# A change to a kernel

A Trainium2 kernel in raw Bass. Each change is traced through the code before it is run; then its result is given, and at the end why.

## The inputs

From the reference program:

~~~python
D_MODEL = 1024
BATCH = 1
SEQ = 512
DEPTH = 2
N_MIXERS = 2
N_NSA_LAYERS = (DEPTH + 1) // 2
N_RG_LAYERS = DEPTH // 2
EPS = 1e-6
NSA_HEADS = 16
NSA_GROUPS = 4
NSA_HPG = NSA_HEADS // NSA_GROUPS
HEAD_DIM = 64
CMP_STRIDE = 16
CMP_BLOCK = 2 * CMP_STRIDE
CMP_HIDDEN = 256
SEL_BLOCK = 64
SEL_TOP_N = 8
WINDOW = 512
Q_BLOCK = 128
N_BRANCH = 3
Q_DIM = NSA_HEADS * HEAD_DIM
KV_DIM = NSA_GROUPS * HEAD_DIM
NSA_IN = Q_DIM + 6 * KV_DIM + N_BRANCH * NSA_HEADS
RNN_WIDTH = 1408
RNN_BLOCKS = 16
RNN_BLOCK_W = RNN_WIDTH // RNN_BLOCKS
CONV_WIDTH = 4
RG_C = 8.0
FFN_HIDDEN = ((8 * D_MODEL // 3 + 255) // 256) * 256
N_ATTN_LAYERS = (DEPTH + 1) // 2
N_RWKV_LAYERS = DEPTH // 2
DA_HEADS = 8
DA_HEAD_DIM = D_MODEL // (2 * DA_HEADS)
DA_QBLOCK = 128
RMS_EPS = 1e-5
RW_HEAD = 64
RW_HEADS = D_MODEL // RW_HEAD
RW_DECAY_LORA = max(32, int(round(1.8 * D_MODEL ** 0.5 / 32)) * 32)
RW_AAA_LORA = max(32, int(round(1.8 * D_MODEL ** 0.5 / 32)) * 32)
RW_GN_EPS = 64e-5
def setup_inputs(seed=0):
    out = dict(first_inputs(seed))
    for name, value in second_inputs(seed + 1).items():
        if name != "x":
            out[name + "_2"] = value
    return out
def setup_inputs(seed=0):
    import zlib
    import numpy as np
    out = dict(_drawn_inputs(seed))
    spreads = {}
    factors = {'nsa_cmp_pos': 3.14,
     'nsa_q_gain': 5.862,
     'nsa_k_gain': 5.378,
     'rg_b_a': 8.0,
     'rg_b_x': 8.0,
     'attn_subln_g_2': 6.655,
     'rw_w1_2': 8.0,
     'rw_w2_2': 8.0,
     'rw_a0_2': 5.053,
     'rw_k_k_2': 7.627,
     'rw_k_a_2': 5.778,
     'rw_lnx_g_2': 21.73,
     'rw_lnx_b_2': 25.229,
     'moe_rg_b_2': 4.776,
     'moe_re_b_2': 6.945}
    for name, (base, spread) in spreads.items():
        noise = np.random.default_rng([zlib.crc32(name.encode()), seed]).standard_normal(out[name].shape)
        drawn = base * np.exp(spread * noise) if base else spread * noise
        out[name] = __import__('jax').numpy.asarray(drawn.astype(out[name].dtype))
    for name, factor in factors.items():
        out[name] = (out[name] * factor).astype(out[name].dtype)
    return out
~~~

## The kernel

This version passes the check below. Parts that the changes do not touch are left out, as marked.

~~~python
import math
from contextlib import ExitStack
import concourse.bass as bass
from concourse import mybir
F32 = mybir.dt.float32
F32R = mybir.dt.float32r
BF16 = mybir.dt.bfloat16
I32 = mybir.dt.int32
U32 = mybir.dt.uint32
P = 128
SEQ = 512
D = 1024
KD = D // P
TC = SEQ // P
HD = 64
FFN = 2816
RNN = 1408
RB = 16
RW = RNN // RB
KR = RNN // P
# ... lines 21 to 28 left out
        self.eng, self.sem, self.n, self.base = eng, sem, 0, None
    def link(self, ins):
        self.n += 1
        ins.then_inc(self.sem, 1)
        self.eng.wait_ge(self.sem, self.n if self.base is None else self.base + self.n)
        return ins
    def round(self, it, links):
        self.start, self.links = self.n, links
        self.base = it * links
# ... lines 38 to 41 left out
        self.base = None
# ... lines 43 to 63 left out
    def __init__(self, B, name, st, kt, cols, loads, tile=None):
# ... lines 65 to 70 left out
def dense(B, name, n, tiles, kt, kp, width, loads, x, act_body=None, dve_body=None, unrolled=False, xhi=None, xlo=None, is_split=False, pool_body=None, dve_head=None, norm=None, early=None, sp_tail=None, slots=None):
    nc, ACT, ALU = B.nc, B.ACT, B.ALU
    with ExitStack() as st:
# ... lines 74 to 82 left out
        ps = st.enter_context(nc.psum_tensor(name + "_ps", [P, 2 * tiles, SEQ], F32))
# ... lines 84 to 111 left out
        def _(pe):
            def products(i, slot, r):
# ... lines 114 to 121 left out
                for o, k in order:
                    cols = slice(o * width, (o + 1) * width)
# ... lines 124 to 210 left out
        last = B.nc.tensor.matmul(out[c * 32:(c + 1) * 32, 0:P], B.ones_d[:, 0:32], src[:, c * P:(c + 1) * P], start=(k == 0), stop=(k == KD - 1))
# ... lines 212 to 214 left out
        last = B.nc.tensor.matmul(out[:, c * P:(c + 1) * P], B.ident[:, 32 * c:32 * c + 1].broadcast_to([P, P]), rows, start=True, stop=True)
    return last
class RmsModulate:
    def __init__(self, B, name, st, gain, layer, part, scaled, rstd, summed_early=False):
        nc = B.nc
        self.summed_early = summed_early
        self.B, self.gain, self.layer, self.part, self.t, self.rstd = B, gain, layer, part, scaled, rstd
        self.coef = st.enter_context(nc.sbuf_tensor(name + "_coef", [P, KD], F32))
        self.ps = st.enter_context(nc.psum_tensor(name + "_ps", [P, SEQ], F32))
        self.act_squared, self.dve_squared = B.sem(name + "_act_squared"), B.sem(name + "_dve_squared")
        self.summed, self.rooted, self.coef_ready, self.inverted, self.spreaded, self.scaled = (B.sem(f"{name}_{s}") for s in (
            "summed", "rooted", "coef_ready", "inverted", "spreaded", "scaled"))
# ... lines 227 to 229 left out
        B = self.B
# ... lines 231 to 233 left out
        B = self.B
# ... lines 235 to 237 left out
        B = self.B
# ... lines 239 to 245 left out
    def spread(self, pe):
# ... lines 247 to 249 left out
        B = self.B
# ... lines 251 to 253 left out
        B = self.B
# ... lines 255 to 257 left out
        B, ALU = self.B, self.B.ALU
        B.nc.vector.scalar_tensor_tensor(out=self.coef[:], in0=B.modT[:, self.layer, self.part + 1], scalar=1.0,
                                         in1=B.cols(self.gain, self.layer * KD, KD), op0=ALU.add, op1=ALU.mult).then_inc(self.coef_ready, 1)
# ... lines 261 to 267 left out
        B, ALU = self.B, self.B.ALU
        B.nc.vector.scalar_tensor_tensor(out=self.t[:, k], in0=B.xT[:, k], scalar=self.coef[:, k:k + 1], in1=self.ps[:],
                                         op0=ALU.mult, op1=ALU.mult).then_inc(self.scaled, 1)
    def remainder(self, k, xlo, xhi):
        B, ALU = self.B, self.B.ALU
        return B.nc.vector.scalar_tensor_tensor(out=xlo, in0=self.t[:, k], scalar=B.modT[:, self.layer, self.part, k:k + 1],
                                                in1=xhi.bitcast(F32), op0=ALU.add, op1=ALU.subtract)
def constants(B, norm, early):
    nc, A = B.nc, B.A
    ACT, ALU = B.ACT, B.ALU
    with ExitStack() as st:
        ps = st.enter_context(nc.psum_tensor("c_ps", [P, 7, 512], F32))
        xrow = st.enter_context(nc.sbuf_tensor("c_xrow", [P, TC, D], F32))
        vrow = st.enter_context(nc.sbuf_tensor("c_vrow", [P, NV, P], F32))
        modw = st.enter_context(nc.sbuf_tensor("c_modw", [P, KD, 2 * D], F32))
        modrow = st.enter_context(nc.sbuf_tensor("c_modrow", [P, 512], F32))
        m_loaded = [B.sem(f"c_m_loaded{k}") for k in range(KD)]
        cond_ready, m_summed, m_rowed, m_turned, vec_ready = (B.sem("c_" + s) for s in ("cond_ready", "m_summed", "m_rowed", "m_turned", "vec_ready"))
# ... lines 286 to 288 left out
        B.cmp_mask = st.enter_context(nc.sbuf_tensor("c_cmp_mask", [P, TC, 32], F32))
        B.router_loaded = nc.alloc_semaphore("router_loaded")
        B.y_dram = nc.dram_tensor("expert_rows", (ROOM * BLK, D), F32, kind="Internal").ap()
        pool_chain, turned, taken, masks_zero = B.sem("c_pool_chain"), B.sem("c_turned"), B.sem("c_taken"), B.sem("c_masks_zero")
        block = st.enter_context(nc.Block())
        B.vec = {}
# ... lines 295 to 306 left out
        def _(sp):
# ... lines 308 to 310 left out
            sp.wait_ge(m_loaded[KD - 1], 16)
            early.load(sp)
        @block.vector
        def _(dve):
            nc.vector.memset(vrow[:], 0.0).then_inc(masks_zero, 1)
            nc.vector.memset(B.ones_d[:], 1.0 / D).then_inc(ones_ready, 1)
# ... lines 317 to 323 left out
            for u in range(4):
                dve.wait_ge(turned, u + 1)
                for q in range(2):
                    nc.vector.tensor_copy(B.xT[:, 2 * u + q], ps[:, (2 * u + q) % 4]).then_inc(taken, 1)
            dve.wait_ge(turned, 5)
# ... lines 329 to 331 left out
            dve.wait_ge(m_turned, 1)
            nc.vector.tensor_tensor(B.modT[:, 0, 0:2].rearrange("p a (h j) -> p (a h) j", j=4),
                                    psR.rearrange("p (j t x) -> p t j x", t=4, x=32)[:, :, :, 0],
                                    B.cols("ada_b", 0, 2 * KD).rearrange("p (t j) -> p t j", j=4), ALU.add)
        @block.scalar
        def _(act):
            act.dma_start(xrow[:], A["x"].rearrange("b (c p) d -> p (b c) d", p=P)).then_inc(x_loaded, 16)
            w = A["ada_w"][0].rearrange("(k p) n -> p k n", p=P)
            for k in range(KD):
                if k == 2:
                    act.wait_ge(v_loaded, 16 * len(dmas))
                act.dma_start(modw[:, k], w[:, k, 0:2 * D]).then_inc(m_loaded[k], 16)
            act.wait_ge(vec_ready, 1)
            nc.scalar.activation(B.cond[:], B.cols("c"), ACT.Silu).then_inc(cond_ready, 1)
# ... lines 346 to 348 left out
            act.wait_ge(m_summed, 1)
            nc.scalar.activation(modrow[:], psM, ACT.Copy).then_inc(m_rowed, 1)
        @block.gpsimd
        def _(pool):
            chain = Chain(pool, pool_chain)
            chain.link(nc.gpsimd.memset(B.ident[:], 0.0))
            chain.link(nc.gpsimd.affine_select(out=B.ident[:], in_=B.ident[:], compare_op=ALU.not_equal, fill=1.0,
# ... lines 356 to 363 stand in the diff
                                               base=-31, pattern=[[P, TC], [-16, 32]], channel_multiplier=1))
            nc.gpsimd.tensor_copy(B.ident_b[:], B.ident[:])
            nc.gpsimd.tensor_copy(B.causal_b[:], B.causal[:])
            nc.gpsimd.tensor_copy(B.cmp_mask_b[:], B.cmp_mask[:])
            for h in range(2):
# ... lines 369 to 376 stand in the diff
                                 (B.br[:, layer, 0:GROUPS], A["moe_rg_b_2"][layer:layer + 1, :]),
                                 (B.br[:, layer, GROUPS:], A["moe_re_b_2"][layer:layer + 1, :])):
                    pool.dma_start(dst, src).then_inc(B.router_loaded, 16)
        @block.tensor
        def _(pe):
            pe.wait_ge(x_loaded, 16)
            pe.wait_ge(pool_chain, 2)
            for u in range(4):
                if u >= 2:
                    pe.wait_ge(taken, 2 * (u - 1))
                for q in range(2):
                    k = 2 * u + q
                    for c in range(TC):
                        last = nc.tensor.transpose(ps[:, k % 4, c * P:(c + 1) * P], xrow[:, c, k * P:(k + 1) * P], B.ident[:])
                last.then_inc(turned, 1)
            pe.wait_ge(v_loaded, 16 * len(dmas))
            for tile in range(NV):
                last = nc.tensor.transpose(ps[:, 4 + tile // 4, (tile % 4) * P:(tile % 4 + 1) * P], vrow[:, tile, :], B.ident[:])
            last.then_inc(turned, 1)
            pe.wait_ge(cond_ready, 1)
            pe.wait_ge(ones_ready, 1)
            for k in range(KD):
                pe.wait_ge(m_loaded[k], 16)
# ... lines 400 to 404 left out
            last.then_inc(m_summed, 1)
            norm.spread(pe)
            pe.wait_ge(taken, KD)
            pe.wait_ge(m_rowed, 1)
            for j in range(4):
                last = nc.tensor.transpose(psR[:, j * P:(j + 1) * P], modrow[:, j * P:(j + 1) * P], B.ident[:])
            last.then_inc(m_turned, 1)
def add_mixed(B, layer, part, tiles=2):
# ... lines 413 to 419 left out
def ffn(B, layer):
    nc, A, ACT, ALU = B.nc, B.A, B.ACT, B.ALU
# ... lines 422 to 424 left out
    with ExitStack() as st:
        with ExitStack() as s2:
            normed = s2.enter_context(nc.sbuf_tensor(f"ffn{layer}_normed", [P, KD, SEQ], F32))
# ... lines 428 to 433 left out
        with ExitStack() as s2:
# ... lines 435 to 437 left out
            gated = s2.enter_context(nc.sbuf_tensor(f"ffn{layer}_silu", [P, 2, SEQ], F32))
# ... lines 439 to 458 left out
def nsa(B):
    nc, A, ACT, ALU = B.nc, B.A, B.ACT, B.ALU
# ... lines 461 to 471 left out
    with ExitStack() as st:
# ... lines 473 to 501 left out
        with ExitStack() as s2:
# ... lines 503 to 512 left out
            heads = s2.enter_context(nc.sbuf_tensor("cp_heads", [24, 12, P], F32R))
# ... lines 514 to 526 left out
            psO = s2.enter_context(nc.psum_tensor("cp_psO", [P, SEQ], F32))
# ... lines 528 to 534 left out
            turned, v_taken, squared, summed, rooted, root_inverted, q_scaled, inverted = (B.sem("cp_" + s) for s in (
                "turned", "v_taken", "squared", "summed", "rooted", "root_inverted", "q_scaled", "inverted"))
            gate_hi, gate_lo, gate_sums, gate_done, gated = (B.sem("cp_" + s) for s in ("gate_hi", "gate_lo", "gate_sums", "gate_done", "gated"))
            hidden, activated, w2_doubled, keys_made, keys_squared, keys_summed, keys_rooted, keys_taken, values_made = (B.sem("cp_" + s) for s in (
                "hidden", "activated", "w2_doubled", "keys_made", "keys_squared", "keys_summed", "keys_rooted", "keys_taken", "values_made"))
            spread, scaled, heads_ready, r_hi = (B.sem("cp_" + s) for s in ("spread", "scaled", "heads_ready", "r_hi"))
# ... lines 541 to 546 left out
            def _(pe):
# ... lines 548 to 582 left out
                for u in range(12):
                    pe.wait_ge(squared, u + 1)
                    nc.tensor.matmul(psS[0:24], B.half_in[:, u], sq[:, u % 4], start=(u == 0), stop=(u == 11)).then_inc(summed, 1)
# ... lines 586 to 590 left out
                pe.wait_ge(heads_ready, 1)
# ... lines 592 to 598 left out
                last.then_inc(gated, 1)
# ... lines 600 to 622 left out
            @block.scalar
            def _(act):
                def square(u):
# ... lines 626 to 632 stand in the diff
                    act.wait_ge(turned, v + 1)
                    nc.scalar.activation(vnat[:, :, v], turn[v].rearrange("p (c d) -> p c d", d=P), ACT.Copy).then_inc(v_taken, 1)
                for u in range(4, 12):
                    act.wait_ge(summed, u - 3)
                    square(u)
                act.wait_ge(summed, 12)
                nc.scalar.activation(rstd[:], psS[0:24], ACT.Sqrt, bias=B.eps_rms[0:24, 0:1]).then_inc(rooted, 1)
                act.wait_ge(gate_sums, 1)
                nc.scalar.activation(gT[:], psT[0:48], ACT.Sigmoid).then_inc(gate_done, 1)
                act.wait_ge(q_scaled, 1)
                nc.scalar.activation(rhi[:], rstd[:], ACT.Copy).then_inc(r_hi, 1)
                act.wait_ge(hidden, 1)
                nc.scalar.activation(hid[:], psR[0][:, :, 0:4 * NC], ACT.Silu).then_inc(activated, 1)
                act.wait_ge(gated, 1)
                for a in range(2):
                    for h in range(2):
                        nc.scalar.activation(gates[:, :, 4 * a:4 * a + 4, h], psG[:, :, (2 * a + h) * 12:(2 * a + h + 1) * 12].rearrange("p c (n b) -> p c n b", b=3), ACT.Copy)
# ... lines 650 to 652 left out
                nc.scalar.activation(ksq[:], psN, ACT.Sqrt, bias=B.eps_rms[:, 0:1]).then_inc(keys_rooted, 1)
# ... lines 654 to 659 left out
            def _(dve):
                chain = Chain(dve, chain_sem)
                def build_rows(v):
# ... lines 663 to 669 left out
                    if v == 0:
                        dve.wait_ge(turned, 4)
# ... lines 672 to 675 left out
                def scale(u):
                    t = HEADED[u]
                    dve.wait_ge(spread, u + 1)
# ... lines 679 to 704 left out
                for h in range(2):
                    half = slice(h * HD, (h + 1) * HD)
                    by_group = lambda T: T.rearrange("p (a h c) -> p a h c", a=2, h=2)[:, :, h]
                    last = nc.vector.scalar_tensor_tensor(out=kcz[half, :, h, 0:NC], in0=by_group(psO[half, 0:4 * NC]), scalar=B.cols("k_gain", 0, 1)[half],
# ... lines 709 to 721 left out
        dense(B, "nsa_out", 4, 2, KD, P, P, out_loads, None, dve_body=add_mixed(B, 0, 2), xhi=ohi, xlo=olo, is_split=True, early=early)
def nsa_attention(B, projT, kz, kcz, vnat, vcz, gates, ohi, olo, early):
    nc, A, ACT, ALU = B.nc, B.A, B.ACT, B.ALU
# ... lines 725 to 732 stand in the diff
        prob = sb("prob", [P, 2, 2, SEQ])
        probT = sb("probT", [P, 2, 2, SEQ])
        negm = sb("negm", [P, 2, 2])
        sums = sb("sums", [P, 2, 2])
        inv = sb("inv", [P, 2, 2])
# ... lines 738 to 740 left out
        modw = sb("modw", [P, KD, D])
        modrow = sb("modrow", [P, 256])
        psS = st.enter_context(nc.psum_tensor("na_psS", [P, 2, 2, SEQ], F32))
        psT = st.enter_context(nc.psum_tensor("na_psT", [P, 2, SEQ], F32))
        psO = st.enter_context(nc.psum_tensor("na_psO", [P, SEQ], F32))
        psC = st.enter_context(nc.psum_tensor("na_psC", [P, SEQ], F32))
        scored, maxed, exped, inverted, normed, turned = (B.sem("na_" + s) for s in ("scored", "maxed", "exped", "inverted", "normed", "turned"))
        taken = [B.sem(f"na_taken{h}") for h in range(2)]
        valued, hi_taken, out_taken = (B.sem("na_" + s) for s in ("valued", "hi_taken", "out_taken"))
        c_scored, c_shifted, c_exped, c_weighed, c_normed, c_turned, c_taken, c_valued, chain_sem = (
            B.sem("na_c_" + s) for s in ("scored", "shifted", "exped", "weighed", "normed", "turned", "taken", "valued", "chain"))
        m_loaded, m_summed, m_rowed, m_turned, m_added = (B.sem("na_m_" + s) for s in ("loaded", "summed", "rowed", "turned", "added"))
# ... lines 753 to 756 left out
        def _(sp):
            early.load(sp)
            for r, (layer, part) in enumerate(PARTS):
                if r:
                    sp.wait_ge(m_summed, r)
                sp.dma_start(modw[:], A["ada_w"][layer].rearrange("(k p) n -> p k n", p=P)[:, :, part * D:(part + 1) * D]).then_inc(m_loaded, 16)
        @block.tensor
        def _(pe):
# ... lines 765 to 815 left out
            def modulation_rows(r):
                pe.wait_ge(m_loaded, 16 * (r + 1))
                if r:
                    pe.wait_ge(m_added, r)
                for k in range(KD):
                    for t in range(4):
                        last = nc.tensor.matmul(psC[t * 32:(t + 1) * 32, 0:256], B.cond[:, k:k + 1].broadcast_to([P, 32]), modw[:, k, t * 256:(t + 1) * 256],
                                                start=(k == 0), stop=(k == KD - 1))
                last.then_inc(m_summed, 1)
            def turn_modulation(r):
                pe.wait_ge(m_rowed, r + 1)
                for c in range(2):
                    last = nc.tensor.transpose(psC[:, 256 + c * P:256 + (c + 1) * P], modrow[:, c * P:(c + 1) * P], B.ident[:])
                last.then_inc(m_turned, 1)
# ... lines 830 to 832 left out
            for u in range(U):
# ... lines 834 to 842 left out
                    turn_blocks(it)
                if l == 2:
                    value_blocks(it)
                    if rounds_of[it] > 0:
# ... lines 847 to 856 stand in the diff
            chain = Chain(dve, chain_sem)
            V = nc.vector
            wide = lambda ap: ap.unsqueeze(3).broadcast_to([P, 2, TC, 32])
            def top(v):
# ... lines 861 to 877 left out
            def invert(u):
                dve.wait_ge(exped, 2 * (u + 1))
                V.reciprocal(inv[:, u % 2], sums[:, u % 2]).then_inc(inverted, 1)
            def add_modulation(r):
                layer, part = PARTS[r]
                by_tile = lambda ap: ap.rearrange("p (t c) -> p t c", c=2)
                dve.wait_ge(m_turned, r + 1)
                V.tensor_tensor(by_tile(B.modT[:, layer, part]), turned_c.rearrange("p (c t j) -> p t c j", c=2, t=4)[:, :, :, 0],
                                by_tile(B.cols("ada_b", (layer * 6 + part) * KD, KD)), ALU.add).then_inc(m_added, 1)
# ... lines 887 to 889 left out
            for u in range(U):
# ... lines 891 to 901 left out
                dve.wait_ge(turned, 2 * (u + 1))
# ... lines 903 to 905 left out
                    V.tensor_tensor(olo[:, it - 1], psO[:], ohi[:, it - 1].bitcast(F32), ALU.subtract).then_inc(out_taken, 1)
                if l == 1:
                    dve.wait_ge(c_turned, it + 1)
# ... lines 909 to 916 stand in the diff
        def _(act):
            def exps(v):
                it, i, b = UNITS[v]
                act.wait_ge(maxed, v + 1)
                if v >= 2:
                    act.wait_ge(turned, 2 * (v - 1))
                for h in range(2):
                    nc.scalar.activation(prob[:, v % 2, h, 0:(i + 1) * P], psS[:, v % 2, h, 0:(i + 1) * P], ACT.Exp,
                                         bias=negm[:, v % 2, h:h + 1], accum_out=sums[:, v % 2, h:h + 1]).then_inc(exped, 1)
# ... lines 926 to 928 left out
            def take_rows(r):
                act.wait_ge(m_summed, r + 1)
                nc.scalar.activation(modrow[:], psC[:, 0:256], ACT.Copy).then_inc(m_rowed, 1)
            def take_out(it):
                act.wait_ge(valued, 8 * (it + 1))
                nc.scalar.activation(ohi[:, it], psO[:], ACT.Copy).then_inc(hi_taken, 1)
# ... lines 935 to 937 left out
            for u in range(U):
# ... lines 939 to 942 left out
                act.wait_ge(turned, 2 * u + 1)
                nc.scalar.activation(probT[:, u % 2, 0, 0:(i + 1) * P], psT[:, 0, 0:(i + 1) * P], ACT.Copy).then_inc(taken[0], 1)
                if l == 0 and it:
                    take_out(it - 1)
                if u + 2 < U:
                    if l == 6:
                        exps_of_blocks(it + 1)
# ... lines 950 to 957 stand in the diff
            for u in range(U):
                it, i, b = UNITS[u]
                pool.wait_ge(inverted, u + 1)
                for h in range(2):
                    part = prob[:, u % 2, h, 0:(i + 1) * P]
                    last = nc.gpsimd.tensor_scalar(part, part, inv[:, u % 2, h:h + 1], gates[:, i, it, h, 1 + b:2 + b], ALU.mult, ALU.mult)
                last.then_inc(normed, 1)
                if u % 8 == 0:
                    pool.wait_ge(c_weighed, it + 1)
                    nc.gpsimd.tensor_tensor(pc[:], pc[:], cs[:, 3].unsqueeze(3).broadcast_to([P, 2, TC, 32]), ALU.mult).then_inc(c_normed, 1)
def rg_lru(B):
    nc, A, ACT, ALU = B.nc, B.A, B.ACT, B.ALU
# ... lines 970 to 972 left out
    GROUP = 3
    with ExitStack() as st:
        yhi = st.enter_context(nc.sbuf_tensor("rg_yhi", [P, KR, SEQ], F32R))
        ylo = st.enter_context(nc.sbuf_tensor("rg_ylo", [P, KR, SEQ], F32R))
# ... lines 977 to 981 left out
        conv = scope.enter_context(nc.sbuf_tensor("rg_conv", [P, KR, SEQ], F32))
        inner = scope.enter_context(nc.sbuf_tensor("rg_inner", [P, 2, SEQ], F32))
# ... lines 984 to 986 left out
        band = scope.enter_context(nc.sbuf_tensor("rg_band", [P, 2, (3 * KR - 2) * P], F32))
# ... lines 988 to 999 left out
        tanhed, gelued, convolved, conv_chain, cubed, band_zeroed, band_loaded = (
            B.sem("rg_" + s) for s in ("tanhed", "gelued", "convolved", "conv_chain", "cubed", "band_zeroed", "band_loaded"))
# ... lines 1002 to 1004 left out
        def gelu_product(dve, i):
            dve.wait_ge(tanhed, i + 1)
            nc.vector.scalar_tensor_tensor(out=gT[:, i], in0=inner[:, i % 2], scalar=1.0, in1=gT[:, i], op0=ALU.add, op1=ALU.mult).then_inc(gelued, 1)
        def take(i, slot, ps):
# ... lines 1009 to 1012 left out
            if i >= 2:
                act.wait_ge(gelued, i - 1)
# ... lines 1015 to 1020 left out
        def convolve(dve, i, slot, ps):
            def link(k, ins):
                ins.then_inc(conv_chain, 1)
                dve.wait_ge(conv_chain, i * 4 + (k + 2))
# ... lines 1025 to 1030 left out
            nc.vector.scalar_tensor_tensor(out=conv[:, i], in0=tap(3), scalar=B.cols("rg_conv_w", i + 3 * KR, 1), in1=conv[:, i], op0=ALU.mult, op1=ALU.add).then_inc(convolved, 1)
            link(3, nc.vector.tensor_scalar(inner[:, slot], inner[:, slot], 0.044715, 1.0, ALU.mult, ALU.add))
            nc.vector.tensor_tensor(inner[:, slot], inner[:, slot], gT[:, i], ALU.mult).then_inc(cubed, 1)
        def load_band(pool):
            nc.gpsimd.memset(band[:], 0.0).then_inc(band_zeroed, 1)
            pool.wait_ge(band_zeroed, 1)
            for g, name in enumerate(("rg_w_a", "rg_w_x")):
                for n, t, at, end in pieces:
                    c = band_at(t, t) + n * RW - t * P
                    pool.dma_start(band[at - t * P:end - t * P, g, c:c + RW], A[name][0, n, at - n * RW:end - n * RW, :]).then_inc(band_loaded, 16)
# ... lines 1041 to 1043 left out
        dense(B, "rg_in", KR, 2, KD, P, P,
              lambda w, i: [(w[:, :, 0:P], w_in[:, :, i * P:(i + 1) * P]),
                            (w[:, :, P:2 * P], w_in[:, :, i * P + RNN:(i + 1) * P + RNN])],
              None, act_body=take, dve_body=convolve, xhi=xhi, xlo=xlo, unrolled=True, norm=RmsModulate(B, "n1_1", x_scope, "norm1_g", 1, 0, gT[:, 0:KD], conv[:, KR - 1]), pool_body=load_band, dve_head=pad, slots=(came[:].rearrange("p (k n) -> p k n", k=KD), in_second[:]))
        x_scope.close()
        with ExitStack() as s2:
            sb = lambda name, shape: s2.enter_context(nc.sbuf_tensor("rga_" + name, shape, F32))
            a = sb("a", [P, 2 * GROUP, SEQ])
            th = sb("th", [P, 2 * GROUP, SEQ])
# ... lines 1053 to 1059 stand in the diff
                "products", "decayed", "squared", "widened", "rooted", "scanned", "y_ready", "y_split"))
            groups = [range(0, 3), range(3, 6), range(6, 9), range(9, KR)]
            block = s2.enter_context(nc.Block())
            SL = 2 * GROUP
# ... lines 1064 to 1080 stand in the diff
                act.wait_ge(lam_ready, 1)
                nc.scalar.activation(t[:, 2], t[:, 1], ACT.Exp, scale=-1.0).then_inc(lam_exp, 1)
                act.wait_ge(decay_ready, 1)
                def finish(group):
                    for j in group:
                        nc.scalar.activation(a[:, j % SL], a[:, j % SL], ACT.Exp, scale=decay[:, 1, j:j + 1]).then_inc(decayed, 1)
                    for j in group:
                        act.wait_ge(widened, j + 1)
                        nc.scalar.activation(th[:, j % SL], th[:, j % SL], ACT.Sqrt).then_inc(rooted, 1)
                def split(group):
                    for j in group:
                        act.wait_ge(y_ready, j + 1)
                        nc.scalar.activation(yhi[:, j], conv[:, j], ACT.Copy).then_inc(y_split, 1)
                for m, group in enumerate(groups):
                    for j in group:
# ... lines 1096 to 1112 stand in the diff
                for group in groups:
                    for j in group:
                        pool.wait_ge(gated, 2 * j + 2)
                        pool.wait_ge(multiplied, min(2 * (j + 2), 2 * KR))
                        nc.gpsimd.tensor_tensor(conv[:, j], ig[:, j % GROUP], conv[:, j], ALU.mult).then_inc(products, 1)
                    for j in group:
# ... lines 1119 to 1121 left out
                        nc.gpsimd.tensor_tensor(q[:, j % 2], a[:, j % SL], a[:, j % SL], ALU.mult).then_inc(squared, 1)
            @block.vector
            def _(dve):
                chain = Chain(dve, chain_sem)
                lam = B.cols("rg_lam")
                chain.link(nc.vector.tensor_scalar(t[:, 0], lam, -1.0, None, ALU.mult))
                nc.vector.tensor_tensor(t[:, 1], t[:, 0], lam, ALU.max).then_inc(lam_ready, 1)
                gelu_product(dve, KR - 1)
# ... lines 1130 to 1141 left out
                def split(group):
                    for j in group:
                        dve.wait_ge(y_split, j + 1)
                        nc.vector.tensor_tensor(ylo[:, j], conv[:, j], yhi[:, j].bitcast(F32), ALU.subtract)
                for m, group in enumerate(groups):
                    if m:
                        split(groups[m - 1])
                    for j in group:
                        dve.wait_ge(squared, j + 1)
                        nc.vector.scalar_tensor_tensor(out=th[:, j % SL], in0=q[:, j % 2], scalar=1.0, in1=th[:, j % SL], op0=ALU.add, op1=ALU.mult).then_inc(widened, 1)
                    for j in group:
                        dve.wait_ge(rooted, j + 1)
                        dve.wait_ge(products, j + 1)
                        chain.link(nc.vector.tensor_tensor(conv[:, j], conv[:, j], th[:, j % SL], ALU.mult))
                        nc.vector.tensor_tensor_scan(conv[:, j], a[:, j % SL], conv[:, j], 0.0, ALU.mult, ALU.add).then_inc(scanned, 1)
                        dve.wait_ge(scanned, j + 1)
# ... lines 1158 to 1163 stand in the diff
ALPHA = (2 * 2) ** 0.25
def add_deepnorm(B):
    nc, ALU = B.nc, B.ALU
# ... lines 1167 to 1170 left out
class LayerNorm:
    def __init__(self, B, name, gain, bias, layer, sq, rows, sums, squares):
        self.B, self.gain, self.bias, self.layer = B, gain, bias, layer
        self.sq, self.mean, self.rstd, self.sums, self.squares = sq, rows[:, 0:P], rows[:, P:2 * P], sums, squares
        self.summed, self.mean_taken, self.averaged, self.centred, self.squared, self.varied = (B.sem(f"{name}_{s}") for s in (
            "summed", "mean_taken", "averaged", "centred", "squared", "varied"))
        self.rooted, self.inverted, self.spreaded, self.scaled, self.normed = (B.sem(f"{name}_{s}") for s in (
            "rooted", "inverted", "spreaded", "scaled", "normed"))
    def sum(self, pe):
        B = self.B
        for k in range(KD):
            last = sum_by_chunk(B, self.sums, B.xT[:, k], k)
        last.then_inc(self.summed, 1)
# ... lines 1184 to 1189 left out
    def spread(self, pe):
        pe.wait_ge(self.inverted, 1)
        spread_chunks(self.B, self.squares, self.rstd).then_inc(self.spreaded, 1)
    def square(self, act):
        B, nc, ACT = self.B, self.B.nc, self.B.ACT
        act.wait_ge(self.summed, 1)
        nc.scalar.activation(self.mean, self.sums[:, 0:P], ACT.Copy).then_inc(self.mean_taken, 1)
# ... lines 1197 to 1199 left out
    def root(self, act):
        B, nc, ACT = self.B, self.B.nc, self.B.ACT
        act.wait_ge(self.varied, 1)
        nc.scalar.activation(self.rstd, self.squares[:, 0:P], ACT.Sqrt, bias=B.eps_ln[:, 0:1]).then_inc(self.rooted, 1)
    def affine(self, act):
        B, nc, ACT = self.B, self.B.nc, self.B.ACT
        for k in range(KD):
            act.wait_ge(self.scaled, k + 1)
            nc.scalar.activation(B.xT[:, k], B.xT[:, k], ACT.Identity, bias=B.cols(self.bias, self.layer * KD + k, 1),
                                 scale=B.cols(self.gain, self.layer * KD + k, 1)).then_inc(self.normed, 1)
    def centre(self, dve):
        B, nc, ALU = self.B, self.B.nc, self.B.ALU
# ... lines 1212 to 1218 left out
        B, nc, ALU = self.B, self.B.nc, self.B.ALU
# ... lines 1220 to 1223 left out
def diff_attention(B):
    nc, A, ACT, ALU = B.nc, B.A, B.ACT, B.ALU
# ... lines 1226 to 1229 left out
    N = KD * TC
    LAST = TC - 1
    with ExitStack() as st:
# ... lines 1233 to 1236 left out
        with ExitStack() as s2:
# ... lines 1238 to 1249 left out
            psO = s2.enter_context(nc.psum_tensor("da_psO", [P, TC, P], F32))
            psV = s2.enter_context(nc.psum_tensor("da_psV", [P, TC, P], F32))
            scored, maxed, exped, combined, turned, taken, valued, o_taken, squared, v_turned, v_taken = (B.sem("da_" + x) for x in (
                "scored", "maxed", "exped", "combined", "turned", "taken", "valued", "o_taken", "squared", "v_turned", "v_taken"))
            summed, varied, rooted, scaled, o_turned, hi_taken, lo_taken, lam_prod, lam_summed, lam_exp, chain_sem = (B.sem("da_" + x) for x in (
# ... lines 1255 to 1336 left out
            def _(act):
                def exps(v):
# ... lines 1339 to 1341 left out
                    for c in range(2):
                        nc.scalar.activation(prob[:, v % 2, c, 0:keys(v)], psS[:, v % 2, c, 0:keys(v)], ACT.Exp,
                                             bias=negm[:, v % 2, c:c + 1], accum_out=sums[:, c, v:v + 1]).then_inc(exped, 1)
# ... lines 1345 to 1462 left out
BLK = 32
MAXB = EXPERTS + 2 * SEQ // BLK
ROOM = MAXB + 4
UNITS = 10
PARTS = 3
def norm_moe(B, layer, gain, bias):
    nc, A, ACT, ALU = B.nc, B.A, B.ACT, B.ALU
    N = f"moe{layer}_"
# ... lines 1471 to 1473 left out
    KH = HID // P
    with ExitStack() as st:
        sb = lambda s, name, shape, dt=F32: s.enter_context(nc.sbuf_tensor(N + name, shape, dt))
# ... lines 1477 to 1480 left out
        with ExitStack() as s2:
# ... lines 1482 to 1488 left out
            before = sb(s2, "before", [P, P])
# ... lines 1490 to 1511 left out
            gated, h = (scratch[:, c:c + P].rearrange("p (a n) -> p a n", a=2) for c in (KD * BLK + P, KD * BLK + 2 * P))
# ... lines 1513 to 1515 left out
            ps = s2.enter_context(nc.psum_tensor(N + "ps", [P, 8, 512], F32))
# ... lines 1517 to 1521 left out
            summed, mean_taken, averaged, centred, squared, varied, rooted, inverted, spreaded = (B.sem(N + s) for s in (
# ... lines 1523 to 1567 left out
            def _(pool):
# ... lines 1569 to 1572 left out
                chain.link(nc.gpsimd.affine_select(out=before[:], in_=before[:], compare_op=ALU.is_ge, fill=1.0, base=0,
                                                   pattern=[[-1, P]], channel_multiplier=1))
# ... lines 1575 to 1592 left out
            def _(pe):
# ... lines 1594 to 1637 left out
                def expert_block(b, e):
                    pe.wait_ge(x_ready, b + 2)
                    for a in range(2):
                        for k in range(KD):
                            cols = ring[:, (PARTS * e + k // KH) % UNITS, k % KH].rearrange("p (g a m j i) -> p a j g m i", g=2, a=2, m=2, j=4)[:, a]
# ... lines 1643 to 1812 left out
        with ExitStack() as s2:
# ... lines 1814 to 1816 left out
            weighed, summed, turned = (B.sem(N + "c_" + s) for s in ("weighed", "summed", "turned"))
# ... lines 1818 to 1843 left out
def combine_and_store(B, N, y_dram, dest, gate):
    nc, ACT, ALU = B.nc, B.ACT, B.ALU
    with ExitStack() as st:
        sb = lambda name, shape: st.enter_context(nc.sbuf_tensor(N + "e_" + name, shape, F32))
        yg, xr, sq, done = sb("yg", [P, 2, TC, D]), sb("xr", [P, TC, D]), sb("sq", [P, D]), sb("done", [P, TC, D])
        gain, bias = sb("gain", [P, D]), sb("bias", [P, D])
        total, less, spare, root, rstd, shift = (sb(x, [P, TC]) for x in ("total", "less", "spare", "root", "rstd", "shift"))
        ps = st.enter_context(nc.psum_tensor(N + "e_ps", [P, 8, 512], F32))
        got = [[B.sem(f"{N}e_got{k}{c}") for c in range(TC)] for k in range(2)]
        rows_loaded, turned, x_taken, joined, summed, centre_ready, squared, rooted, inverted, normed, gained, finished, stored = (
# ... lines 1854 to 1933 left out
def rwkv_operands(B, AR, K, Bt, Vn, bonus, scale, l_dram, xt_dram, x_dram):
    nc, A, ACT, ALU = B.nc, B.A, B.ACT, B.ALU
    At, R, S = AR[:, 0], AR[:, 1], AR[:, 1]
# ... lines 1937 to 1942 left out
    with ExitStack() as st:
        sb = lambda s, name, shape, dt=F32: s.enter_context(nc.sbuf_tensor("ro_" + name, shape, dt))
# ... lines 1945 to 1964 left out
        inv = sb(st, "inv", [16, SEQ])
        ps = st.enter_context(nc.psum_tensor("ro_ps", [P, 8, SEQ], F32))
        proj, psO, psB, psV = ps[:, 0:2], ps[:, 2:4], ps[:, 2:4], ps[:, 6:8].rearrange("p q (c d) -> p q c d", d=HD)
# ... lines 1968 to 1975 left out
        keyed, k_taken, squared, summed, rooted, inverted, spread = (B.sem("ro_" + x) for x in (
# ... lines 1977 to 2023 left out
        def _(pe):
# ... lines 2025 to 2027 left out
            def inner(q):
# ... lines 2029 to 2040 left out
            def sum_squares(u):
                pe.wait_ge(squared, u + 1)
                nc.tensor.matmul(psN, B.half_in[:, u, 0:16], sq[:, u % 2], start=(u == 0), stop=(u == KD - 1)).then_inc(summed, 1)
            def spread_norm(u):
                pe.wait_ge(inverted, 1)
                if u >= 2:
# ... lines 2047 to 2053 stand in the diff
                    last = nc.tensor.matmul(psK[:, u, :, c], rk[:, u % 2, c * P:(c + 1) * P], B.head_mean[:, 0::HD], start=True, stop=True)
                last.then_inc(bonus_summed, 1)
            def turn_values(u):
                pe.wait_ge(v_copied, u + 1)
                if u >= 2:
                    pe.wait_ge(v_taken, u - 1)
                for c in range(NCH):
                    for h in range(2):
                        half = slice(h * HD, (h + 1) * HD)
                        last = nc.tensor.matmul(psV[half, u % 2, c], V[:, u % 2, c * CH:(c + 1) * CH], B.ident[:, half], start=True, stop=True)
# ... lines 2064 to 2333 left out
    nc, A, ACT, ALU = B.nc, B.A, B.ACT, B.ALU
    w_o = A["rw_w_o_2"][0].rearrange("(k p) n -> p k n", p=P)
    with ExitStack() as st:
        sb = lambda s, name, shape, dt=F32: s.enter_context(nc.sbuf_tensor("rw_" + name, shape, dt))
# ... lines 2338 to 2340 left out
        Bt = sb(st, "B", [P, KD, SEQ])
# ... lines 2342 to 2364 left out
def rwkv_result(B, AR, K, Vn, bonus, mixed_g, g_w1, ohi, olo, early):
    nc, A, ACT, ALU = B.nc, B.A, B.ACT, B.ALU
# ... lines 2367 to 2370 left out
    with ExitStack() as st:
        sb = lambda name, shape: st.enter_context(nc.sbuf_tensor("rwy_" + name, shape, F32))
# ... lines 2373 to 2375 left out
        ps = st.enter_context(nc.psum_tensor("rwy_ps", [P, 4, SEQ], F32))
        psO = st.enter_context(nc.psum_tensor("rwy_psO", [P, 2, SEQ], F32))
        psH = st.enter_context(nc.psum_tensor("rwy_psH", [RP, 2, SEQ], F32))
        sem = lambda name: B.sem("rwy_" + name)
        w2_loaded, gain_loaded, hidden, activated, produced, gate_taken = sem("w2_loaded"), sem("gain_loaded"), sem("hidden"), sem("activated"), sem("produced"), sem("gate_taken")
        summed, centred, squared, varied, rooted, chain_sem = sem("summed"), sem("centred"), sem("squared"), sem("varied"), sem("rooted"), sem("chain")
        valued, gained, scaled, added, turned, gated, hi_done = sem("valued"), sem("gained"), sem("scaled"), sem("added"), sem("turned"), sem("gated"), sem("hi_done")
# ... lines 2383 to 2565 left out
def wkv(B, AR, K, Bt, Vn, scale, l_dram, xt_dram, x_dram, bonus, mixed_g, tmp, g_w1):
    nc, ACT, ALU = B.nc, B.ACT, B.ALU
    A, R = 0, 1
    PQ, N = 4, 2 * NCH
# ... lines 2570 to 2574 left out
    with ExitStack() as st:
        sb = lambda name, shape: st.enter_context(nc.sbuf_tensor("wkv_" + name, shape, F32))
# ... lines 2577 to 2586 left out
        ps = st.enter_context(nc.psum_tensor("wkv_ps", [P, 8, SEQ], F32))
        sem = lambda name: B.sem("wkv_" + name)
# ... lines 2589 to 2592 left out
        prod_done, turned, masked, bk_taken = sem("prod_done"), sem("turned"), sem("masked"), sem("bk_taken")
# ... lines 2594 to 2815 left out
def build(nc, A, out):
    B = Build()
    B.nc, B.A, B.out = nc, A, out
    B.ACT, B.ALU = mybir.ActivationFunctionType, mybir.AluOpType
    held = []
    def sem(name):
        held.append(nc.alloc_semaphore(name))
        return held[-1]
    B.sem = sem
# ... lines 2825 to 2828 left out
    B.recycle = recycle
# ... lines 2830 to 2844 left out
    B.upper_copies = ("nsa_q_gain", "nsa_k_gain")
    B.vector_rows = [t0, t1, t2, t3, [flat("ada_b")]]
    def cols(name, start=0, n=None):
        name = {"q_gain": "nsa_q_gain", "k_gain": "nsa_k_gain"}.get(name, name)
        tile, at, count = B.vec[name]
        n = count if n is None else n
        return B.vecT[:, tile * P + at + start:tile * P + at + start + n]
    B.cols = cols
    B.gate_col = lambda layer, part, k: B.modT[:, layer, part, bass.ds(k, 1)]
    with ExitStack() as st:
        def sb(name, shape, dt=F32):
            return st.enter_context(nc.sbuf_tensor(name, shape, dt))
        B.xT = sb("xT", [P, KD, SEQ])
        B.ident = sb("ident", [P, P])
        B.ones_d = sb("ones_d", [P, P])
        B.ones_p = sb("ones_p", [P, P])
        B.ones = sb("ones", [P, P])
        B.head_mean = sb("head_mean", [P, P])
        B.causal = sb("causal", [P, P])
        B.ident_b = sb("ident_b", [P, P], BF16)
# ... lines 2865 to 2871 stand in the diff
        B.wr = sb("wr", [P, 2, KD, GROUPS + EXPERTS])
        B.br = sb("br", [1, 2, GROUPS + EXPERTS])
        B.eps_rms = sb("eps_rms", [P, 1])
        B.eps_ln = sb("eps_ln", [P, 1])
        B.eps_gn = sb("eps_gn", [P, 1])
# ... lines 2877 to 2885 left out
_INS = ["x", "c", "ada_w", "ada_b", "norm1_g", "norm2_g", "nsa_w_in", "nsa_w_out", "nsa_cmp_pos", "nsa_cmp_w1",
        "nsa_cmp_w2", "nsa_q_gain", "nsa_k_gain", "rg_w_in", "rg_conv_w", "rg_conv_b", "rg_w_a", "rg_b_a", "rg_w_x",
        "rg_b_x", "rg_lam", "rg_w_out", "ffn_w_in", "ffn_w_out", "ln1_g_2", "ln1_b_2", "ln2_g_2", "ln2_b_2",
# ... lines 2889 to 2898 left out
    arrays, A = {}, {}
# ... lines 2900 to 2902 left out
        A[name] = nc.dram_tensor(f"in_{name}", a.shape, _mybir.dt.from_np(a.dtype), kind="ExternalInput").ap()
# ... lines 2904 to 2907 left out
~~~

## The check

Each version is built for the chip and then run in the instruction-level simulator with its race detector on. The run must end, and the outputs must be finite and agree with the reference within bounds. A version can fail by a data race, a semaphore race, a deadlock, NaN or inf, wrong values, a read of memory that it has not written, or a refusal by the build. The simulator fills memory that was never written with NaN and refuses most reads of bytes that still belong to an earlier tile. The race detector takes semaphore waits and drains, with what follows from them, as order. Queue order serves between TensorE's matmuls and transposes, except in the row-tile case below; on another engine it does not order a compute instruction's write after an earlier compute instruction's read, whatever the distance. It also counts as data races, when nothing orders them, two engines on one PSUM bank and 32-partition quadrant, reads included; two matmuls from different row tiles of one tiling mode into one bank and quadrant; and two Pool instructions in which different Q7 cores both read or both write the same 16 partitions, the cores being counted from each operand's start partition. A wait on an engine's compute instruction covers its earlier compute instructions. Most reads of SBUF or PSUM bytes last written under another tensor's name are refused, padding included.

## Change 1, to the kernel above

~~~diff
--- before.py
+++ after.py
@@ -356,8 +356,7 @@
                                                base=0, pattern=[[-1, P]], channel_multiplier=1))
             nc.gpsimd.memset(B.causal[:], 0.0)
             nc.gpsimd.memset(B.cmp_mask[:], 0.0)
-            nc.gpsimd.memset(B.half_in[:], 0.0)
-            chain.link(nc.gpsimd.memset(B.half_out[:], 0.0))
+            chain.link(nc.gpsimd.memset(B.half_in[:], 0.0))
             chain.link(nc.gpsimd.affine_select(out=B.causal[:], in_=B.causal[:], compare_op=ALU.is_ge, fill=NEG,
                                                base=0, pattern=[[-1, P]], channel_multiplier=1))
             chain.link(nc.gpsimd.affine_select(out=B.cmp_mask[:], in_=B.cmp_mask[:], compare_op=ALU.is_ge, fill=NEG,
@@ -369,8 +368,6 @@
                 chain.link(nc.gpsimd.affine_select(out=B.half_in[64 * h:64 * h + 64], in_=B.half_in[64 * h:64 * h + 64],
                                         compare_op=ALU.not_equal, fill=1.0 / HD, base=h,
                                         pattern=[[2, 12], [-1, 24]], channel_multiplier=0))
-            chain.link(nc.gpsimd.affine_select(out=B.half_out[:], in_=B.half_out[:], compare_op=ALU.not_equal, fill=1.0,
-                                               base=0, pattern=[[-2, 12], [-1, 2], [0, 64]], channel_multiplier=1))
             for layer in range(2):
                 for dst, src in ((B.wr[:, layer, :, 0:GROUPS], A["moe_rg_w_2"][layer].rearrange("(k p) n -> p k n", p=P)),
                                  (B.wr[:, layer, :, GROUPS:], A["moe_re_w_2"][layer].rearrange("(k p) n -> p k n", p=P)),
@@ -626,7 +623,7 @@
                     nc.scalar.activation(sq[:, u % 4], projT[:, HEADED[u]], ACT.Square).then_inc(squared, 1)
                 act.wait_ge(small_loaded, 48)
                 nc.scalar.activation(whi_g[:], wg[:], ACT.Copy).then_inc(gate_hi, 1)
-                nc.scalar.activation(heads[:], B.half_out[:].rearrange("r u h d -> r u (h d)"), ACT.Copy).then_inc(heads_ready, 1)
+                nc.scalar.activation(heads[:].rearrange("r u (h d) -> r u h d", h=2), B.half_out, ACT.Copy).then_inc(heads_ready, 1)
                 for u in range(4):
                     square(u)
                 for v in range(4):
@@ -725,8 +722,8 @@
     X = mybir.AxisListType.X
     UNITS = [(it, i, b) for it in range(8) for i in range(TC) for b in range(2)]
     U = len(UNITS)
-    PARTS = [(0, p) for p in range(2, 6)] + [(1, p) for p in range(6)]
-    rounds_of = [0, 2, 2, 2, 1, 1, 1, 1]
+    PARTS = [(0, p) for p in range(2, 6)] + [(1, p) for p in range(2)]
+    rounds_of = [0, 1, 1, 1, 1, 1, 1, 0]
     first_round = [sum(rounds_of[:it]) for it in range(8)]
     with ExitStack() as st:
         sb = lambda name, shape, dt=F32: st.enter_context(nc.sbuf_tensor("na_" + name, shape, dt))
@@ -847,10 +844,6 @@
                         modulation_rows(first_round[it])
                 if l == 3 and rounds_of[it] > 0:
                     turn_modulation(first_round[it])
-                if l == 4 and rounds_of[it] > 1:
-                    modulation_rows(first_round[it] + 1)
-                if l == 5 and rounds_of[it] > 1:
-                    turn_modulation(first_round[it] + 1)
             value(U - 1)
         @block.vector
         def _(dve):
@@ -909,8 +902,6 @@
                     V.tensor_copy(pcT[:].rearrange("p h q -> p (h q)"), turned_c).then_inc(c_taken, 1)
                 if l == 3 and rounds_of[it] > 0:
                     add_modulation(first_round[it])
-                if l == 5 and rounds_of[it] > 1:
-                    add_modulation(first_round[it] + 1)
             dve.wait_ge(hi_taken, 8)
             V.tensor_tensor(olo[:, 7], psO[:], ohi[:, 7].bitcast(F32), ALU.subtract).then_inc(out_taken, 1)
         @block.scalar
@@ -950,8 +941,6 @@
                     exps(u + 2)
                 if l == 2 and rounds_of[it] > 0:
                     take_rows(first_round[it])
-                if l == 4 and rounds_of[it] > 1:
-                    take_rows(first_round[it] + 1)
             take_out(7)
         @block.gpsimd
         def _(pool):
@@ -1053,7 +1042,13 @@
             ig = sb("ig", [P, GROUP, SEQ])
             q = sb("q", [P, 2, SEQ])
             t = sb("t", [P, 6, KR])
-            ps = s2.enter_context(nc.psum_tensor("rga_ps", [P, 8, SEQ], F32))
+            modw = sb("modw", [P, 2, 2 * D])
+            ps = s2.enter_context(nc.psum_tensor("rga_ps", [P, 6, SEQ], F32))
+            ps_m = s2.enter_context(nc.psum_tensor("rga_psM", [P, 2, SEQ], F32))
+            m_loaded = [B.sem(f"rga_m_loaded{s}") for s in range(2)]
+            m_summed, m_rowed, m_turned = (B.sem("rga_m_" + s) for s in ("summed", "rowed", "turned"))
+            modrow = inner
+            ada_w = A["ada_w"][1].rearrange("(k p) n -> p k n", p=P)
             chain_sem, multiplied, gated, tanhed_a, lam_ready, lam_exp, decay_ready = (
                 B.sem("rga_" + s) for s in ("chain", "multiplied", "gated", "tanhed", "lam_ready", "lam_exp", "decay_ready"))
             products, decayed, squared, widened, rooted, scanned, y_ready, y_split = (B.sem("rga_" + s) for s in (
@@ -1064,17 +1059,41 @@
             @block.sync
             def _(sp):
                 early.load(sp)
+                for m in range(2 * KD):
+                    if m >= 2:
+                        sp.wait_ge(m_summed, m - 1)
+                    sp.dma_start(modw[:, m % 2], ada_w[:, m // 2, (1 + m % 2) * 2 * D:(2 + m % 2) * 2 * D]).then_inc(m_loaded[m % 2], 16)
             @block.tensor
             def _(pe):
+                def modulation_rows(m):
+                    k, h = m // 2, m % 2
+                    pe.wait_ge(m_loaded[h], 16 * (k + 1))
+                    for t in range(4):
+                        last = nc.tensor.matmul(ps_m[t * 32:(t + 1) * 32, h], B.cond[:, k:k + 1].broadcast_to([P, 32]), modw[:, h, t * 512:(t + 1) * 512],
+                                                start=(k == 0), stop=(k == KD - 1))
+                    last.then_inc(m_summed, 1)
+                def turn_modulation():
+                    pe.wait_ge(m_rowed, 1)
+                    pe.wait_ge(gated, 2 * KR)
+                    for h in range(2):
+                        for j in range(4):
+                            last = nc.tensor.transpose(ps[:, h, j * P:(j + 1) * P], modrow[:, h, j * P:(j + 1) * P], B.ident[:])
+                    last.then_inc(m_turned, 1)
                 for j in range(KR):
-                    if j >= 4:
-                        pe.wait_ge(gated, 2 * (j - 3))
+                    if j >= 3:
+                        pe.wait_ge(gated, 2 * (j - 2))
                     near = [u for u in (j - 1, j, j + 1) if 0 <= u < KR]
                     for g in range(2):
                         for u in near:
                             at = band_at(u, j)
-                            last = nc.tensor.matmul(ps[:, 2 * (j % 4) + g], band[:, g, at:at + P], conv[:, u], start=(u == near[0]), stop=(u == near[-1]))
+                            last = nc.tensor.matmul(ps[:, 2 * (j % 3) + g], band[:, g, at:at + P], conv[:, u], start=(u == near[0]), stop=(u == near[-1]))
                         last.then_inc(multiplied, 1)
+                    if 3 <= j < KR - 1:
+                        modulation_rows(2 * (j - 3))
+                        modulation_rows(2 * (j - 3) + 1)
+                for m in range(2 * (KR - 4), 2 * KD):
+                    modulation_rows(m)
+                turn_modulation()
             @block.scalar
             def _(act):
                 gelu_tanh(act, KR - 1)
@@ -1096,17 +1115,21 @@
                         if j >= SL:
                             act.wait_ge(scanned, j - SL + 1)
                         act.wait_ge(multiplied, 2 * j + 1)
-                        nc.scalar.activation(a[:, j % SL], ps[:, 2 * (j % 4)], ACT.Sigmoid, bias=B.cols("rg_b_a", j, 1)).then_inc(gated, 1)
+                        nc.scalar.activation(a[:, j % SL], ps[:, 2 * (j % 3)], ACT.Sigmoid, bias=B.cols("rg_b_a", j, 1)).then_inc(gated, 1)
                         act.wait_ge(multiplied, 2 * j + 2)
                         if j >= GROUP:
                             act.wait_ge(products, j - GROUP + 1)
-                        nc.scalar.activation(ig[:, j % GROUP], ps[:, 2 * (j % 4) + 1], ACT.Sigmoid, bias=B.cols("rg_b_x", j, 1)).then_inc(gated, 1)
+                        nc.scalar.activation(ig[:, j % GROUP], ps[:, 2 * (j % 3) + 1], ACT.Sigmoid, bias=B.cols("rg_b_x", j, 1)).then_inc(gated, 1)
                         act.wait_ge(gated, 2 * j + 1)
                         nc.scalar.activation(th[:, j % SL], a[:, j % SL], ACT.Tanh, scale=decay[:, 0, j:j + 1]).then_inc(tanhed_a, 1)
                     act.wait_ge(tanhed_a, group[-1] + 1)
                     if m:
                         split(groups[m - 1])
                     finish(group)
+                act.wait_ge(m_summed, 2 * KD)
+                act.wait_ge(tanhed, KR)
+                act.wait_ge(gelued, KR)
+                nc.scalar.activation(modrow[:], ps_m[:], ACT.Copy).then_inc(m_rowed, 1)
                 split(groups[-1])
             @block.gpsimd
             def _(pool):
@@ -1158,6 +1181,11 @@
                         nc.vector.scalar_tensor_tensor(out=conv[:, j], in0=conv[:, j], scalar=0.5, in1=gT[:, j], op0=ALU.mult, op1=ALU.mult).then_inc(y_ready, 1)
                 dve.wait_ge(y_ready, KR)
                 split(groups[-1])
+                dve.wait_ge(m_turned, 1)
+                for h in range(2):
+                    nc.vector.tensor_tensor(B.modT[:, 1, 2 + 2 * h:4 + 2 * h].rearrange("p a (h j) -> p (a h) j", j=4),
+                                            ps[:, h].rearrange("p (j t x) -> p t j x", t=4, x=32)[:, :, :, 0],
+                                            B.cols("ada_b", (8 + 2 * h) * KD, 2 * KD).rearrange("p (t j) -> p t j", j=4), ALU.add)
         scope.close()
         dense(B, "rg_out", KD, 1, KR, P, P,
               out_loads, None, dve_body=add_mixed(B, 1, 2, tiles=1), xhi=yhi, xlo=ylo, is_split=True, early=early)
@@ -2047,7 +2075,9 @@
                     pe.wait_ge(finished, u - 1)
                 else:
                     pe.wait_ge(out_taken, 2 * KD)
-                nc.tensor.matmul(psB[:, u % 2], B.half_out[0:16, u].rearrange("r h d -> r (h d)"), inv[:], start=True, stop=True).then_inc(spread, 1)
+                for h in range(2):
+                    last = nc.tensor.matmul(psB[h * HD:(h + 1) * HD, u % 2], B.ident[0:16, 2 * u + h:2 * u + h + 1].broadcast_to([16, HD]), inv[:], start=True, stop=True)
+                last.then_inc(spread, 1)
             def sum_bonus(u):
                 pe.wait_ge(bonused, u + 1)
                 for c in range(TC):
@@ -2865,7 +2895,7 @@
         B.causal_b = sb("causal_b", [P, P], BF16)
         B.cmp_mask_b = sb("cmp_mask_b", [P, TC, 32], BF16)
         B.half_in = sb("half_in", [P, 12, 24])
-        B.half_out = sb("half_out", [24, 12, 2, 64])
+        B.half_out = B.ident[0:24, 0:24].rearrange("r (u h) -> r u h", h=2).unsqueeze(3).broadcast_to([24, 12, 2, HD])
         B.vecT = sb("vecT", [P, NV * P])
         B.cond = sb("cond", [P, KD])
         B.modT = sb("modT", [P, 2, 6, KD])
~~~

### Trace

1. Hunks in order.
   - constants: the `half_out` memset and affine_select go; the link moves to the `half_in` memset (`pool_chain`).
   - nsa: `heads` is filled from the new `B.half_out`, an AP.
   - nsa_attention: `PARTS` shrinks to 6, `rounds_of` becomes `[0,1,1,1,1,1,1,0]`, and the second-round calls go on PE, DVE and ACT.
   - rg_lru, second block: new `modw` [P,2,2048], `ps` 8 to 6 banks, `ps_m` 2 banks, five semaphores, `modrow = inner`; SP loads; PE ring 4 to 3 plus `modulation_rows` and `turn_modulation`; ACT banks `j%3` and a copy into `modrow`; DVE writes `B.modT[:, 1, 2:6]`.
   - rwkv_operands: one spread matmul becomes two with M=64.
   - build: `B.half_out` becomes a view of `B.ident[0:24, 0:24]`.

2. Does `pool_chain` still order Pool? The two affine_selects after the memsets need `causal` and `cmp_mask` zeroed. The link now sits on the `half_in` memset, issued after both, and a wait on a later compute instruction of that engine covers its earlier compute instructions. PE's `pool_chain` wait is for 2, which are the two `ident` links ahead of the hunk. The `half_in` selects stay linked. The waits removed belonged to `half_out` alone.

3. Is the view right? Old: value 1 where r = 2u+h. New: `ident[r, 2u+h]`, the same. Its shape is [24,12,2,64], with free steps 2, 1, 0. `heads` viewed as `r u h d` matches, so the ACT operand has three free dims. `ident` is written in the constants block and read in a later block. The `heads` name and its F32R output are unchanged.

4. nsa rounds. `first_round` = [0,0,1,2,3,4,5,6]; the sum is 6 = len(PARTS). At it=1, r=0: rows at l=2, ACT take at l=2, turn and add at l=3. At it=6, r=5 is (1,1). At it=7 nothing runs, as at it=0. SP loads r after `m_summed >= r`; PE's `m_added >= r` gates reuse of `psC`. Single-round iterations 4 to 7 already ran this path. The lines where PE and DVE guard `psC` for block scores are partly left out; the printed ones use `rounds_of` and `first_round`. Layer 1 parts 0 and 1, needed by the rg_in norm, are still made here.

5. Are parts 2 to 5 of layer 1 made before use? Their printed reader is `add_mixed(B, 1, 2, ...)` in rg_out, after the second rg block; `ffn(B, 1)` is later. DVE writes them at the end of that block.

6. PE ring by hand. j=0,1,2 use banks 0-1, 2-3, 4-5. j=3 waits `gated >= 2`, both gates of j=0, then writes banks 0-1. j=7 waits 10, both gates of j=4 (banks 2-3). j=10 waits 16, gates of j=7 (banks 2-3). ACT reads `2*(j%3)` and +1, matching. No reader is overtaken.

7. Does the tighter ring deadlock? ACT's `finish` of group 0 needs `widened`, thus Pool's products 0..2, thus `multiplied >= 8`, thus PE's j=3, which needs `gated >= 2`; ACT has already issued six gates. Group 1 needs `multiplied >= 14`, PE's j=6, needing `gated >= 8`, the gates of j=3, issued before that finish. Group 2 needs 20, j=9, needing 14, gates of j=6, issued at its start. The last group needs 22, with j=10 needing 16. No cycle follows.

8. Modulation counts. The loop at j=3..9 does m=0..13; `range(14, 16)` does the rest: sixteen. For m=2, SP waits `m_summed >= 1`, so slot 0 is read; for m=15 it waits 14, the product of m=13 in slot 1. `m_loaded[h]` reaches 16(k+1), and slot h's next DMA is issued only after PE has seen the full count, so no two DMAs share a count. SP waits only on PE and PE here only on SP.

9. Matmul operands: `cond` broadcast [P,32] against 512 columns, to partitions 32t..32t+31 of bank h. The Trainium skill's PSUM page states that `first_mm` clears the bank over the quadrants written; each (h,t) has its own bank and quadrant, so alternating h and t clears nothing else. K is 128 throughout, one row tile. The banks total 6+2=8.

10. `modrow = inner`: does the ACT copy overwrite live data? Slot 0 (i=10) is tanhed by ACT and read by DVE in `gelu_product`. The copy waits `tanhed >= KR` and `gelued >= KR`; DVE issues that eleventh product early in the block and it covers i=9's slot. `m_summed >= 16` closes `ps_m`. All four quadrants and both banks are written, so no unwritten byte is copied. The name stays `rg_inner`.

11. Transposes write `ps[:, 0:2]` after `m_rowed` and `gated >= 22`, so ACT's last gate read is done. PE issues nothing later, and DVE reads after `m_turned`. At the tail, ACT signals `m_rowed` before its last split; DVE's last split needs `y_split` from ACT, which does not need `m_turned`.

12. Indices. h=0 loads columns 2D..4D, parts 2 and 3; h=1 loads 4D..6D. Column n = 512t+128j+p lands at partition p, bank column 128j+32t+x. With x=0 as [t,j] it goes to tile 4t+j. Output (a h) gives t and j 4. Bias start (8+2h)·8 equals 6·8+(2+2h)·8. One PSUM input on VectorE is legal.

13. rwkv spread: `ident[0:16, 2u+h]` as [16,64], rhs `inv` [16,512], out partitions 64h..64h+63. For u=7, h=1 the column is 15. Each half receives inv[2u+h], as before. Both have row start 0, start=True covers separate quadrants, and `spread` rises once, on the later matmul; the skill's TensorE page has matmuls completing in order.

14. Space. `modw` adds 16384 bytes in this scope while `half_out` frees 12·2·64·4 = 6144, so growth is 10240. Printed parts: four [11,512] tensors 90112 (`gT` taken likewise), inner 4096, band 31744, a and th 24576, ig 6144, q 4096, t 264, modw 16384: 177416. Known globals add about 26 KiB and the early tile perhaps 5.5 KiB, near the 208 KiB usable. Several allocations are left out, so the total cannot be formed; no printed line shows an overflow.

15. Weighing: values, counts and orders close. The riskiest new access is the ACT copy into `inner`, closed by `act.wait_ge(gelued, KR)`. The main remaining doubt is SBUF room in the second rg block. The forecast is a pass.

Verdict before the run: it passes the check (chance of passing: 82 in 100).

### Result

The version passed the check. It also gave the right result on a Trainium2 chip.

## Why change 1 passed

A near version failed with a data race:

~~~text
PsumBankConflict: PSUM bank conflict (core 0): Activation READ(rga_psM) and the earlier PE WRITE(rga_psM) both use PSUM bank 6, partitions 0-31, and nothing orders them: the earlier instruction is PE instruction #4581 and engine Activation is only synchronized with PE instructions through #4580.
Prior Instruction I-6961 :  PE Matmult wait:S[rga_m_loaded0]>=128 out=[dt.float32@rga_psM_set:[[1024, 32], [1, 512]]] in=[dt.float32@rga_modw_set:[[4096, 128], [1, 512]], dt.float32@cond_set+7:[[8, 128], [0, 32]]] start_tensor_calc=False stop_tensor_calc=True tile_size=(128, 32) tile_position=(0, 0) 
[cut]
~~~

From that version to this one:

~~~diff
--- before.py
+++ after.py
@@ -1127,4 +1127,5 @@
                         split(groups[m - 1])
                     finish(group)
+                act.wait_ge(m_summed, 2 * KD)
                 act.wait_ge(tanhed, KR)
                 act.wait_ge(gelued, KR)
~~~

The riskiest place is the ACT copy of `ps_m` into `modrow`. Its source takes matmuls until just before the transposes of `turn_modulation`, which end PE's part of this block. The j=3..9 trips issue m=0..13, then `for m in range(2 * (KR - 4), 2 * KD)` issues m=14 and 15 after the last `multiplied` increment.

Every other PE count that ACT has waited on by then ends at `multiplied` 22. `tanhed` and `gelued` protect only `inner`. `act.wait_ge(m_summed, 2 * KD)` requires 16 increments, one on the last matmul of each m, so it covers both banks and all four quadrants.

The near version lacks just that line. Its named write waits `rga_m_loaded0`>=128 at position (0, 0) with stop set. That is k=7, h=0, t=0, the first matmul of m=14, into bank 6, partitions 0-31. Activation was ordered only through #4580, one instruction earlier, likely the last `multiplied` product of j=10.

The deciding rule is that two engines on one PSUM bank and quadrant need an order, reads included. The message applies it, and the Trainium skill's PSUM page states it for the chip. The passing version also gave the right result on a chip; the near version on a chip is not run.

The trace in hindsight. Step 10 decided it with "`m_summed >= 16` closes `ps_m`", the very line the near version lacks. Step 15 ranked the same copy as riskiest but credited only the `gelued` line, which guards its destination. 

The recounted figures agree: six rounds for six parts, sixteen modulation products, ring waits 2, 10 and 16, SP's wait of 14 for m=15, growth of 10240 bytes, and the printed sum of 177416.

Step 4 rested partly on unseen guards of `psC`, and step 14 on unseen allocations and estimated globals. The pass settles that the build found room and that the checker saw no conflict on `psC` in this run.

To carry over. When accumulation on PE is interleaved with other products and ends after them, check that the engine reading the PSUM tensor waits on the accumulation's own final count, or on a signal that covers it. Waits on the other products, or on the copy's destination, do not cover it.
